# A change to a kernel

A Trainium2 kernel in Tile. Each change is traced through the code before it is run; then its result is given, and at the end why.

## The inputs

From the reference program:

~~~python
D_MODEL = 2048
BATCH = 1
SEQ = 256
DEPTH = 2
MIX_WIDTH = D_MODEL
GLA_HEADS = 8
GLA_DV = (MIX_WIDTH // 2) // GLA_HEADS
GLA_DK = GLA_DV // 2
GLA_GATE_RANK = 16
GLA_GATE_TAU = 16.0
GLA_CHUNK = 64
SB_HEADS = 8
SB_DH = (MIX_WIDTH // 2) // SB_HEADS
SB_BLOCK = 128
D_FF = 4 * D_MODEL
EPS = 1e-6
COL_SIZES = (
    GLA_HEADS * GLA_DK,
    GLA_HEADS * GLA_DK,
    GLA_HEADS * GLA_DV,
    GLA_HEADS * GLA_DV,
    GLA_GATE_RANK,
    SB_HEADS * SB_DH,
    SB_HEADS * SB_DH,
    SB_HEADS * SB_DH,
)
D_IN = sum(COL_SIZES)
COL_SPLITS = tuple(int(v) for v in np.cumsum(COL_SIZES)[:-1])
kernel_name = "hybrid_gla_stickbreaking_parallel_heads"
_drawn_inputs = setup_inputs
def setup_inputs(seed: int = 0) -> dict:
    key = jax.random.key(seed)
    ks = jax.random.split(key, 16)
    f32 = jnp.float32
    nrm = lambda k, shape, s: jax.random.normal(k, shape, f32) * s
    gain = lambda k, shape: 1.0 + 0.02 * jax.random.normal(k, shape, f32)
    return {
        "x": jax.random.normal(ks[0], (BATCH, SEQ, D_MODEL), f32),
        "attn_norm": gain(ks[1], (DEPTH, D_MODEL)),
        "w_in": nrm(ks[2], (DEPTH, D_MODEL, D_IN), D_MODEL ** -0.5),
        "w_gate_up": nrm(ks[3], (DEPTH, GLA_GATE_RANK, GLA_HEADS * GLA_DK), GLA_GATE_RANK ** -0.5),
        "b_gate": nrm(ks[4], (DEPTH, GLA_HEADS * GLA_DK), 0.1),
        "gla_out_norm": gain(ks[5], (DEPTH, GLA_DV)),
        "sb_q_norm": gain(ks[6], (DEPTH, SB_DH)),
        "sb_k_norm": gain(ks[7], (DEPTH, SB_DH)),
        "sb_out_norm": gain(ks[8], (DEPTH, SB_DH)),
        "w_o": nrm(ks[9], (DEPTH, MIX_WIDTH, D_MODEL), MIX_WIDTH ** -0.5),
        "mlp_norm": gain(ks[10], (DEPTH, D_MODEL)),
        "w_up": nrm(ks[11], (DEPTH, D_MODEL, D_FF), D_MODEL ** -0.5),
        "w_down": nrm(ks[12], (DEPTH, D_FF, D_MODEL), D_FF ** -0.5),
    }
def setup_inputs(seed=0):
    import zlib
    import numpy as np
    out = dict(_drawn_inputs(seed))
    spreads = {}
    factors = {'b_gate': 2.973,
     'gla_out_norm': 6.064,
     'sb_q_norm': 7.746,
     'sb_k_norm': 8.0,
     'sb_out_norm': 3.82}
    for name, (base, spread) in spreads.items():
        noise = np.random.default_rng([zlib.crc32(name.encode()), seed]).standard_normal(out[name].shape)
        drawn = base * np.exp(spread * noise) if base else spread * noise
        out[name] = __import__('jax').numpy.asarray(drawn.astype(out[name].dtype))
    for name, factor in factors.items():
        out[name] = (out[name] * factor).astype(out[name].dtype)
    return out
~~~

## The kernel

This version passes the check below. Parts that the changes do not touch are left out, as marked.

~~~python
import heapq
import math
from contextlib import ExitStack, nullcontext
import concourse.bass as bass
import concourse.tile as tile
from concourse import mybir
from concourse._compat import with_exitstack
from concourse.masks import make_identity
F32 = mybir.dt.float32
F32R = mybir.dt.float32r
BF16 = mybir.dt.bfloat16
AF = mybir.ActivationFunctionType
ALU = mybir.AluOpType
AX = mybir.AxisListType
P = 128
EPS = 1e-6
WARM0, WARM1 = 8, 6
DEPTH = 2
D = 2048
T = 256
NT = T // P
# ... lines 22 to 24 left out
DK = 64
DV = 128
CHUNK = 64
RANK = 16
GATE_TAU = 16.0
NEG = -1e30
C_GQ, C_GK, C_GV, C_GG = 0, 512, 1024, 2048
C_LR = 3072
C_SQ, C_SK, C_SV = 3088, 4112, 5136
class Plan:
    GAP = 0.06
    class Piece:
        def __init__(self, engine, length, fn, deps, lag):
            self.engine, self.length, self.fn, self.lag = engine, length, fn, lag
            self.deps = deps
            self.users = []
            for d in deps:
                d.users.append(self)
    def __init__(self):
        self.pieces = []
    def add(self, engine, length, fn, *deps, lag=0.0):
        flat = []
        for d in deps:
            flat.extend(d if isinstance(d, (list, tuple)) else [d])
        self.pieces.append(Plan.Piece(engine, length, fn, [d for d in flat if d], lag))
        return self.pieces[-1]
    def run(self):
        t = 0.0
        for p in self.pieces:
            if p.engine == "PE":
                p.due = t
                t += p.length
# ... lines 57 to 64 stand in the diff
        order, events, count = [], [], 0
        for p in self.pieces:
            if not p.deps:
                events.append((0.0, count, p))
                count += 1
        came = set()
        while events:
            now, _, p = heapq.heappop(events)
            if p is not None:
                if p.engine in ready:
                    heapq.heappush(ready[p.engine], (p.due, count, p))
                else:
                    came.add(p)
                count += 1
            for e in free:
                if free[e] > now + 1e-9:
                    continue
                if e in ready:
                    if not ready[e]:
                        continue
                    p = heapq.heappop(ready[e])[2]
                elif line[e] and line[e][0] in came:
                    p = line[e].pop(0)
# ... lines 88 to 124 left out
):
# ... lines 126 to 131 left out
    cpool = ctx.enter_context(tc.tile_pool(name="const", bufs=1, side="right"))
    xpool = ctx.enter_context(tc.tile_pool(name="resid", bufs=1, side="right"))
    apool = ctx.enter_context(tc.tile_pool(name="acts", bufs=19))
    ppool = ctx.enter_context(tc.tile_pool(name="parts", bufs=4))
    wpool = ctx.enter_context(tc.tile_pool(name="weights", bufs=3, side="right"))
# ... lines 137 to 140 left out
    def open_scope(space, **want):
        if space in scopes:
            scopes.pop(space).close()
        es = scopes[space] = ExitStack()
        for key, bufs in want.items():
            pools[key] = es.enter_context(
                tc.tile_pool(name=nm(key), bufs=bufs, reuse_waits="tile")
# ... lines 148 to 151 left out
    bpool = ctx.enter_context(
        tc.tile_pool(name="banks", bufs=1, space=PSUM, reuse_waits="tile")
    )
    turn_of = {"ps": 0, "acc": 0}
    def bank_tile(b, name):
        return bpool.tile([P, 512], F32, tag=f"b{b}", name=nm(name))
    def ps_tile():
        turn_of["ps"] += 1
        return bank_tile(4 + (turn_of["ps"] - 1) % 4, "ps")
    def acc_tile():
        turn_of["acc"] += 1
        b = 2 * ((turn_of["acc"] - 1) % 2)
# ... lines 164 to 170 stand in the diff
    def bank(m):
        return bank_tile((1, 6, 5, 7, 2, 4, 3, 8).index(m), f"m{m}_")
    open_scope("sbuf", att=1)
    def stat(n):
        return spool.tile([P, n], F32, tag=f"st{n}", name=nm("st"))
    def f32(ap):
        return ap.bitcast(F32)
    nc.scalar.preload_act_table_set("natural_log_exp_and_others")
    ident = cpool.tile([P, P], F32, name="ident")
    make_identity(nc, ident)
    ident16 = cpool.tile([P, P], BF16, name="ident16")
    mask16 = cpool.tile([P, P], BF16, name="mask16")
    tri = cpool.tile([P, P], F32R, name="tri")
    nones = cpool.tile([P, P], F32R, name="nones")
    gmask = cpool.tile([P, CHUNK], F32, name="gmask")
    reset = cpool.tile([P, T], F32, name="reset")
    kdz = {}
    def new_kdz():
        kdz["t"] = tmp("kdz", [P, 3, 512], bufs=1)
        nc.gpsimd.memset(kdz["t"], 0.0)
    def build_constants():
        nc.vector.tensor_copy(ident16, ident)
        nc.gpsimd.memset(mask16, 0.0)
        nc.gpsimd.affine_select(
            out=mask16, in_=mask16, compare_op=ALU.is_gt, fill=NEG,
            base=0, pattern=[[1, P]], channel_multiplier=-1,
        )
        tri_f, nones_f = tmp("t2", [P, P], bufs=4), tmp("t2", [P, P], bufs=4)
        nc.gpsimd.memset(tri_f, -1.0)
        nc.gpsimd.affine_select(
            out=tri_f, in_=tri_f, compare_op=ALU.is_ge, fill=0.0,
            base=0, pattern=[[-1, P]], channel_multiplier=1,
        )
        nc.vector.tensor_copy(tri, tri_f)
        nc.gpsimd.memset(nones_f, -1.0)
        nc.vector.tensor_copy(nones, nones_f)
        nc.gpsimd.memset(gmask, 1.0)
        for half in range(2):
            nc.gpsimd.affine_select(
                out=gmask[half * CHUNK : (half + 1) * CHUNK, :],
                in_=gmask[half * CHUNK : (half + 1) * CHUNK, :],
                compare_op=ALU.is_ge, fill=0.0,
                base=0, pattern=[[1, CHUNK]], channel_multiplier=-1,
            )
        nc.gpsimd.memset(reset, 1.0)
        nc.gpsimd.memset(
            reset.rearrange("p (n c) -> p n c", c=CHUNK)[:, :, 0:1], 0.0
        )
        new_kdz()
    NA = KT * DEPTH
    NB = NA + 4 * DEPTH
    graw = {}
    gcol = [cpool.tile([P, NA], F32, name="gcol_a"), cpool.tile([P, NB], F32, name="gcol_b")]
    cols = {}
    def load_gains(b, srcs):
        r = 0
        graw[b] = tmp("t2", [P, P], bufs=4)[: (NA, NB)[b]]
        for key, src, n in srcs:
            nc.sync.dma_start(
                graw[b][r : r + DEPTH * n, :], src.rearrange("l (k p) -> (l k) p", p=P)
# ... lines 231 to 233 left out
    def turn_gains(b):
        n = (NA, NB)[b]
        pg = ps_tile()
        nc.tensor.transpose(pg[:, :n], graw[b], ident[:n, :n])
        return nc.vector.tensor_copy(gcol[b], pg[:, :n]).ins
    def gain(key, l, k=0):
        b, r0, n = cols[key]
        c = r0 + l * n + k
        return gcol[b][:, c : c + 1]
    wg = cpool.tile([RANK + 1, 512], F32, name="wg")
    def load_gate_up(l):
        nc.sync.dma_start(wg[0:RANK], w_gate_up[l])
        nc.sync.dma_start(wg[RANK : RANK + 1], b_gate[l : l + 1, :])
    gqk = cpool.tile([P, DEPTH], F32, name="gqk")
    def load_small():
        load_gains(1, (
            ("sq", sb_q_norm, 1), ("sk", sb_k_norm, 1), ("mlp", mlp_norm, KT),
# ... lines 251 to 253 left out
    def finish_small():
        turn_gains(1)
        rq, rk = cols["sq"][1], cols["sk"][1]
        nc.vector.scalar_tensor_tensor(
            gqk, gcol[1][:, rq : rq + DEPTH], 1.0 / math.sqrt(DV),
            gcol[1][:, rk : rk + DEPTH], ALU.mult, ALU.mult,
        )
    xb = [xpool.tile([P, NT, 512], F32, name=f"xb{n}") for n in range(4)]
    xv = x.rearrange("b (t p) d -> p (b t) d", p=P)
    ov = out.rearrange("b (t p) d -> p (b t) d", p=P)
    def load_x(n, parts=1):
        w = 512 // parts
        for i in range(parts):
# ... lines 267 to 269 left out
    held = []
# ... lines 271 to 283 left out
    def inv_rms_parts(ss, n, width):
        v, y, t, t2, rr = stat(n), stat(n), stat(n), stat(n), stat(n)
        def mean():
            nc.vector.tensor_scalar(v, ss, 1.0 / width, EPS, ALU.mult, ALU.add)
        def root():
            nc.scalar.activation(y, v, AF.Ln)
            nc.scalar.activation(y, y, AF.Exp, scale=-0.5)
        def step():
            nc.vector.tensor_tensor(t, y, y, ALU.mult)
            nc.vector.scalar_tensor_tensor(t2, t, -0.5, v, ALU.mult, ALU.mult)
            nc.vector.scalar_tensor_tensor(rr, t2, 1.5, y, ALU.add, ALU.mult)
        return rr, (mean, root, step)
    def inv_rms(ss, n, width):
        rr, parts = inv_rms_parts(ss, n, width)
        for part in parts:
            part()
        return rr
    class Operand:
# ... lines 302 to 306 left out
            return self.t[i]
        def parts(self, k):
            t = self.t[k // 2]
# ... lines 310 to 317 stand in the diff
        def sums():
            a11, a21, a12, a22 = (t[:, k, r * P : (r + 1) * P] for k in range(2) for r in range(2))
            e.append(tmp("e", [P, 3, P], bufs=2))
            nc.vector.tensor_tensor(e[0][:, 2, :], a21, a11, ALU.subtract)
            nc.vector.tensor_tensor(a21, a21, a22, ALU.subtract)
            nc.vector.tensor_tensor(e[0][:, 0, :], a11, a21, ALU.subtract)
            nc.vector.tensor_tensor(e[0][:, 1, :], a12, e[0][:, 0, :], ALU.subtract)
        def high():
            if e:
                op.x[i] = tmp(tag, [P, 3, 2, P], F32R, bufs=3)
                todo.append((op.x[i], e[0]))
            todo.append((op.pair(i), t))
            for d, src in todo:
                nc.scalar.activation(d[:, :, 0, :], src, AF.Copy)
        def low():
            for d, src in todo:
                nc.vector.tensor_tensor(d[:, :, 1, :], src, f32(d[:, :, 0, :]), ALU.subtract)
        return sums, high, low
    def operand_parts(op, n, h2, key, l, place):
        i = 2 * n + h2
        got = []
        def turn():
            pt = place()
            for j in range(2):
                for tt in range(NT):
                    c = (2 * h2 + j) * P
                    nc.tensor.transpose(
                        pt[:, j * T + tt * P : j * T + (tt + 1) * P],
                        xb[n][:, tt, c : c + P], ident,
                    )
            got.extend((pt[:, j * T : (j + 1) * T], gain(key, l, 2 * i + j)) for j in range(2))
        def high():
            d = op.pair(i)
            for j, (src, g) in enumerate(got):
                his.append(
                    nc.scalar.activation(d[:, j, 0, :], src, AF.Copy, scale=g).ins
                )
        def low():
# ... lines 356 to 366 left out
    def norm_operand(op, n, key, l, sums=False):
        for h2 in range(2):
            turn, high, low, scaled = operand_parts(op, n, h2, key, l, ps_tile)
# ... lines 370 to 377 left out
        for tt in range(NT):
# ... lines 379 to 390 left out
        for _ in range(n):
            nc.tensor.transpose(pw[:, :P], ident, ident)
    def row_of(col):
        pb = ps_tile()
        for tt in range(NT):
# ... lines 396 to 398 left out
        row = tmp("row", [P, T], bufs=2)
        nc.vector.tensor_copy(row, pb[:, :T])
        return row
    def weight_parts(w2d, r0, c0, kt, width, fine=False, halves=1, order=lambda k: None):
        full = 2048 // kt
        raw = wpool.tile([P, kt, full], F32, tag="raw", name=nm("raw"))
        src = w2d[r0 : r0 + kt * P, c0 : c0 + width].rearrange("(k p) n -> p k n", p=P)
# ... lines 406 to 408 left out
        for s in range(2):
            hk = kt // 2
            hi = ppool.tile([P, hk, full], F32R, tag="whi", name=nm("whi"), bufs=4)
            lo = ppool.tile([P, hk, full], F32R, tag="wlo", name=nm("wlo"), bufs=4)
# ... lines 413 to 420 left out
                    newest["lo"] = nc.vector.tensor_tensor(
                        lo[:, q : q + step, :width], r, f32(h), ALU.subtract
                    ).ins
            yield hi, lo
    def unit(op, w2d, row0, c0, width, groups=(0, 1, 2, 3), hooks={}, fine=0, split=False, order=lambda i, k: None):
        acc = acc_tile()
        ng = len(groups)
        def mm(g, s, j, whi, wlo, tt):
            k = 4 * g + 2 * s + j
            first = g == groups[0] and s == 0 and j == 0
            last = g == groups[-1] and s == 1 and j == 1
# ... lines 432 to 445 left out
        for i, g in enumerate(groups):
            parts = ahead or prep(i)
            if (fine and not ahead) or (split and i == ng - 1):
                parts = list(parts)
# ... lines 450 to 465 left out
    def unit_t(op, w2d, c0):
        acc = acc_tile()
        for g in range(2):
            for s, (whi, wlo) in enumerate(weight_parts(w2d, 8 * g * P, c0, 8, 256)):
                for j in range(4):
                    k = 8 * g + 4 * s + j
                    xh, _ = op.parts(k)
# ... lines 473 to 504 left out
    def sb_qk(acc, c, nh, h0, rst, scale, dst, wait):
# ... lines 506 to 508 left out
        def part(tt):
            nc.scalar.activation(
                nat[:, tt, :w], acc[tt][:, c : c + w], AF.Copy, scale=rst[:, tt : tt + 1]
            )
            head_sums(ss[:, tt * nh : (tt + 1) * nh], nat[:, tt, :w], nh)
# ... lines 514 to 522 left out
        def turn(h):
            pt = ps_tile()
            for j in range(2):
                for tt in range(NT):
                    nc.tensor.transpose(
                        pt[:, j * T + tt * P : j * T + (tt + 1) * P],
                        nat[:, tt, (h + j) * P : (h + j + 1) * P], ident,
# ... lines 530 to 532 left out
            if scale is None:
                nc.vector.tensor_copy(d, s)
            else:
                nc.vector.tensor_scalar(d, s, scale, None, ALU.mult)
        for i, h in enumerate(range(0, nh, 2)):
            after(wait + i, lambda h=h: turn(h))
    def sb_scores(qT, kT, h):
        zA, zB = ps_tile(), ps_tile()
        for j in range(2):
            nc.tensor.matmul(
                zA[:, j * T : (j + 1) * T], kT[:, h + j, 0:P], qT[:, h + j, :],
                start=(j == 0), stop=False, skip_group_check=True,
            )
            nc.tensor.matmul(
                zB[:, j * P : (j + 1) * P], kT[:, h + j, P:T], qT[:, h + j, P:T],
                start=(j == 0), stop=False, skip_group_check=True,
            )
        for j in range(2):
            for o in (zA[:, j * T : j * T + P], zB[:, j * P : (j + 1) * P]):
                nc.tensor.matmul(
                    o, ident16, mask16, start=False, stop=(j == 1), skip_group_check=True
                )
        za, zb = zA, zB[:, :T]
        W = 3 * T
        a = tmp("ha", [P, W], bufs=1)
        nc.scalar.activation(a[:, : 2 * T], za, AF.Abs)
        nc.scalar.activation(a[:, 2 * T :], zb, AF.Abs)
        nc.scalar.activation(a, a, AF.Exp, scale=-1.0)
# ... lines 561 to 563 left out
        sph = tmp("hh", [P, W], F32R, bufs=1)
        spl = tmp("hl", [P, W], F32R, bufs=1)
        nc.scalar.activation(sph, a, AF.Copy)
        nc.vector.tensor_tensor(spl, a, f32(sph), ALU.subtract)
        return za, zb, sph, spl
    def sb_weights(za, zb, sph, spl):
        for part in (spl, sph):
            p0, p1 = part[:, : 2 * T], part[:, 2 * T :]
# ... lines 572 to 575 left out
            ):
                nc.tensor.matmul(
                    o, lhs, rhs, start=False, stop=(part is sph), skip_group_check=True
                )
        A = tmp("hA", [P, 3 * T], bufs=1)
# ... lines 581 to 596 left out
    def norm_pair(po, o=None):
# ... lines 598 to 616 left out
        for tt in range(NT):
# ... lines 618 to 626 left out
    load_x(0, parts=2)
# ... lines 628 to 631 left out
    for l in range(DEPTH):
# ... lines 633 to 635 left out
        if l == 0:
# ... lines 637 to 648 left out
            after(2, build_constants)
# ... lines 650 to 652 left out
                hT, wl, 0, C_SV, 512, hooks=hooks, fine=1,
                order=lambda i, k: his[4 * i + (3 if i else k)] if i or k else None,
            )
            v = tmp("v4", [P, NT, 512], bufs=2)
            after(3, lambda a=uv, b=v: values(a, b))
        else:
            open_scope("sbuf", att=1)
            new_kdz()
            load_gate_up(l)
            uv = unit(
                hT, wl, 0, C_SV, 512,
                hooks={(0, s): lambda n=2 + s: norm_operand(hT, n, "attn", l) for s in range(2)},
            )
            v = tmp("v4", [P, NT, 512], bufs=2)
            values(uv, v)
        def sb_heads(g, qT, kT, v, first):
            state = {}
            def scores(hp):
                state[hp] = sb_scores(qT, kT, 2 * hp)
                after(3, lambda: weights(hp))
            def weights(hp):
                state[hp] = sb_weights(*state[hp])
                after(1, lambda: outs(hp))
            def outs(hp):
                po = ps_tile()
                for j in range(2):
                    sb_out(po, j, state[hp], v, 2 * hp + j)
                o = norm_pair(po)
                after(3, lambda: to_operand(mixed, 4 + 2 * g + hp, o, gain("so", l)))
            for hp in range(2):
                after(first[hp], lambda hp=hp: scores(hp))
# ... lines 684 to 688 left out
        lr = tmp("lr", [P, NT, RANK], bufs=1)
        for tt in range(NT):
            nc.vector.tensor_scalar(
                lr[:, tt, :], ua[tt][:, :RANK], rst[:, tt : tt + 1], None, ALU.mult
            )
        qT = act_tile(F32)
        sb_qk(ua, RANK, 2, 0, rst, gqk[:, l : l + 1], qT, 5)
        gt = {}
        def gate_rows():
            lrT = tmp("lrT", [RANK + 1, T], bufs=1)
            nc.gpsimd.memset(lrT, 1.0)
            plr = ps_tile()
            for tt in range(NT):
                nc.tensor.transpose(plr[:RANK, tt * P : (tt + 1) * P], lr[:, tt, :], ident)
            nc.vector.tensor_copy(lrT[:RANK, :], plr[:RANK, :T])
            gt["row"] = row_of(rst)
            gt["lrT"] = lrT
        def gates(b):
            if b == 0:
                gt["e"] = [act_tile(F32) for _ in range(3)]
                gt["dec"] = tmp("dec", [P, 4, 4], bufs=1)
            eb, enb, ekd = gt["e"]
            pl = ps_tile()
            for e in range(2):
                ee = 2 * b + e
                nc.tensor.matmul(
                    pl[:, e * T : (e + 1) * T], wg[:, ee * P : (ee + 1) * P], gt["lrT"],
                    start=(e == 0), stop=True, skip_group_check=True,
                )
            a = tmp("t2", [P, 512], bufs=4)
            nc.scalar.activation(a, pl, AF.Abs)
            nc.scalar.activation(a, a, AF.Exp, scale=-1.0)
            nc.scalar.activation(a, a, AF.Ln, bias=1.0)
            nc.vector.scalar_tensor_tensor(a, pl, 0.0, a, ALU.min, ALU.subtract)
            bc = tmp("t2", [P, 512], bufs=4)
            for e in range(2):
                es = slice(e * T, (e + 1) * T)
                nc.vector.tensor_tensor_scan(
                    bc[:, es], reset, a[:, es], 0.0, ALU.mult, ALU.add
                )
            bs = slice(2 * b, 2 * b + 2)
            def fl(t):
                return t[:, bs, :].rearrange("p e t -> p (e t)")
            nc.scalar.activation(fl(eb), bc, AF.Exp, scale=1.0 / GATE_TAU)
            nc.scalar.activation(fl(enb), bc, AF.Exp, scale=-1.0 / GATE_TAU)
            bc3 = bc.rearrange("p (n c) -> p n c", c=CHUNK)
            nc.vector.tensor_tensor(
                a.rearrange("p (n c) -> p n c", c=CHUNK),
                bc3[:, :, CHUNK - 1 : CHUNK].to_broadcast([P, 8, CHUNK]), bc3, ALU.subtract,
            )
            nc.scalar.activation(fl(ekd), a, AF.Exp, scale=1.0 / GATE_TAU)
            nc.gpsimd.tensor_copy(
                gt["dec"][:, bs, :],
                eb[:, bs, :].rearrange("p e (n c) -> p e n c", c=CHUNK)[:, :, :, CHUNK - 1],
            )
            rb = gt["row"].unsqueeze(1).to_broadcast([P, 2, T])
            for t in (eb, enb, ekd):
                nc.gpsimd.tensor_tensor(t[:, bs, :], t[:, bs, :], rb, ALU.mult)
# ... lines 747 to 762 left out
        dec = gt["dec"]
        qz = []
        for b in range(2):
# ... lines 766 to 769 left out
            for half in range(2):
                ps = slice(half * DK, (half + 1) * DK)
                nc.vector.scalar_tensor_tensor(
                    z[ps, :, half, :], t[ps], DK ** -0.5,
                    eb[ps, 2 * b : 2 * b + 2, :], ALU.mult, ALU.mult,
                )
            qz.append(z)
        ke, kd = act_tile(F32), act_tile(F32)
        for b in range(2):
            t = join(unit_t(hT, wl, C_GK + b * 256))
            bs = slice(2 * b, 2 * b + 2)
            nc.vector.tensor_tensor(ke[:, bs, :], t, enb[:, bs, :], ALU.mult)
            nc.vector.tensor_tensor(kd[:, bs, :], t, ekd[:, bs, :], ALU.mult)
        def turn_k(tt):
            pk = ps_tile()
            for e in range(4):
                nc.tensor.transpose(
                    pk[:, e * P : (e + 1) * P], kd[:, e, tt * P : (tt + 1) * P], ident
                )
            for half in range(2 - tt):
                ps = slice(half * CHUNK, (half + 1) * CHUNK)
                nc.vector.tensor_copy(kdz["t"][ps, 2 * tt + half, :], pk[ps, :])
        for tt in range(NT):
            after(1 + tt, lambda tt=tt: turn_k(tt))
        ons = {}
        def gla_pair(e, v, vc):
# ... lines 796 to 816 stand in the diff
                ps = slice(half * CHUNK, (half + 1) * CHUNK)
                sl = slice(n * CHUNK, (n + 1) * CHUNK)
                nc.tensor.matmul(
                    psc[ps, tt * P : (tt + 1) * P], ke[:, e, sl],
                    qz[e // 2][:, e % 2, :, sl],
                    start=(tt == 0), stop=True, skip_group_check=True,
                )
            sc = tmp("t2", [P, 512], bufs=4)
            sc3 = sc.rearrange("p (b c) -> p b c", c=P)
            for half in range(2):
                ps = slice(half * CHUNK, (half + 1) * CHUNK)
                off = slice((1 - half) * CHUNK, (2 - half) * CHUNK)
                nc.gpsimd.memset(sc3[ps, :, off], 0.0)
                nc.vector.tensor_tensor(
                    sc3[ps, :, ps],
                    psc[ps, : 4 * CHUNK].rearrange("p (b c) -> p b c", c=CHUNK),
                    gmask[ps, :].unsqueeze(1).to_broadcast([CHUNK, 4, CHUNK]), ALU.mult,
                )
# ... lines 835 to 860 stand in the diff
        for g in range(2):
            v = values(unit(hT, wl, 0, C_GV + g * 512, 512), tmp("v4", [P, NT, 512], bufs=2))
            for hp in range(2):
                after(1 + 3 * hp, lambda e=2 * g + hp, v=v, c=hp * 2 * P: gla_pair(e, v, c))
        ug = unit(hT, wl, 0, C_GG, 512)
        assert not held
        open_scope("sbuf", mlp=1)
        hm = Operand()
        ssq = new_ssq()
        ssq2 = new_ssq()
# ... lines 871 to 876 stand in the diff
        def vector(dst, a, b, *deps, op=ALU.add):
            return add("DVE", V1, lambda: combine(dst(), a(), b(), op), *deps)
        units = [("g", 0, 0), ("o", 0, 0), ("o", 0, 1)]
        units += [(k, q, n2) for q in range(4) for k in ("up", "down") for n2 in range(2)]
        def pair_order(u):
            if units[u][0] != "o":
                return range(8), {j for j in range(8) if fast(j)}
            if units[u][2] == 0:
                return (4, 5, 6, 7, 0, 1, 2, 3), {0, 1}
# ... lines 886 to 898 stand in the diff
            tot = stat(NT)
            rr, (mean, root, step) = inv_rms_parts(tot, NT, D)
            def total():
                nc.vector.tensor_reduce(tot, ss, AX.X, ALU.add)
                mean()
            a = add("DVE", 0.3, total, sq)
            b = add("ACT", 0.6, root, a)
            return rr, add("DVE", 0.4, step, b)
        def made(f, got, tag_fast, first):
            box = []
            def part(k):
                if not box:
                    box.extend(f())
                box[k]()
            e = first
            if tag_fast:
                e = add("DVE", 1.25, lambda: part(0), first)
            b = add("ACT", A1 * (2 if tag_fast else 1), lambda: part(1), e)
            return add("DVE", 1.1 if tag_fast else V1, lambda: part(2), b)
        def turned(n, h2, m, op, key, ll, sums=False):
            turn, high, low, scaled = operand_parts(op, n, h2, key, ll, lambda: bank(m))
            i = 2 * n + h2
            a = add("PE", 4 * TR, turn, x_done[n], free[m])
# ... lines 922 to 930 left out
        def weights(u, i):
            kind, q, n2 = units[u]
            if kind == "g":
                src = wl[4 * i * P : (4 * i + 4) * P, C_GG + 512 : C_GG + 1024]
            elif kind == "o":
                src = w_o[l][2 * i * P : (2 * i + 2) * P, n2 * 1024 : (n2 + 1) * 1024]
            elif kind == "up":
                c0 = q * 2048 + n2 * 1024
                src = w_up[l][2 * i * P : (2 * i + 2) * P, c0 : c0 + 1024]
            else:
                r0 = q * 2048 + 2 * i * P
                src = w_down[l][r0 : r0 + 2 * P, n2 * 1024 : (n2 + 1) * 1024]
            return src.rearrange("(k p) n -> p k n", p=P)
        def load(u, i):
            box = []
            x = len(raws)
            def fn():
                if x % 4 == 0:
                    box.append(tmp("raw2", [P, 2, 1024], bufs=1))
                else:
                    box.append(wpool.tile([P, 2, 1024], F32, tag="raw", name=nm("raw")))
                dst = box[0]
                if units[u][0] == "g":
                    dst = dst.rearrange("p k (c n) -> p (k c) n", c=2)
                nc.sync.dma_start(dst, weights(u, i))
            readers = []
# ... lines 957 to 983 stand in the diff
        def steps(u, j, is_fast, r, ld, readers):
            kind, q, _ = units[u]
            op = {"g": hT_now, "o": mixed, "up": hm, "down": up.get(q)}[kind]
            def blk(k, tt, j=j):
                sl = slice(tt * P, (tt + 1) * P)
                return lambda: (op.t[j][:, k, 0, sl], op.t[j][:, k, 1, sl])
            if kind == "g":
                for s in range(2):
                    yield parts(
                        lambda s=s: r()[:, s, :].rearrange("p (c n) -> p c n", c=2),
                        readers, ld,
                    ), [(m, [(blk(k, tt, 2 * j + s), k) for k in range(2)])
                        for tt, m in enumerate((1, 6))]
# ... lines 997 to 1002 stand in the diff
                        lambda c=c: r()[:, :, c * 512 : (c + 1) * 512], readers, ld
                    ), [(m, [(blk(k, tt), k) for k in range(2)]) for tt, m in enumerate(ms)]
                return
            box = {}
            def row(k):
# ... lines 1008 to 1010 left out
            def first():
                box["13"] = tmp("ts", [P, 2, 512], bufs=1)
                ends = r().rearrange("p k (c n) -> p (k c) n", c=2)[:, ::3, :]
                combine(box["13"], ends, b12().unsqueeze(1).to_broadcast([P, 2, 512]))
            def fourth():
                box["4"] = tmp("t4", [P, 512], bufs=1)
                combine(box["4"], b12(), r()[:, 1, :512])
            t13 = add("DVE", V2, first, ld, sums13[-1] if sums13 else [])
            t2 = vector(b12, lambda: box["13"][:, 0, :], lambda: r()[:, 1, 512:], t13)
            t4 = add("DVE", V1, fourth, t2, sums4[-1] if sums4 else [])
            readers.extend((t13, t2, t4))
            sums13.append([])
            sums4.append([])
            yield parts(lambda: row(1), readers, ld), [
                (2, [(blk(1, 0), 0)]), (3, [(ext(1), 1)]),
# ... lines 1026 to 1035 left out
        def product(m, blocks, box, begin, end):
            if begin:
                banks[m] = bank(m)
            for i, (a, c) in enumerate(blocks):
                ah, al = a()
                h, lo = box["h"][:, c], box["l"][:, c]
# ... lines 1042 to 1047 left out
        def down_tail(u):
            kind, q, n2 = units[u]
            end = kind == "down" and q == 3 and l + 1 == DEPTH
# ... lines 1051 to 1076 left out
            def half(c, p):
# ... lines 1078 to 1086 left out
        def up_tail(u):
# ... lines 1088 to 1104 left out
            def half(h, p):
                box["r", h] = []
                for tt, m in enumerate(((2, 4), (3, 8))[h]):
# ... lines 1108 to 1110 left out
                    def relu(tt=tt):
                        nc.scalar.activation(
                            box[h][:, tt, :], box[h][:, tt, :], AF.Relu,
                            scale=rr[:, tt : tt + 1],
                        )
                    box["r", h].append(add("ACT", A1, relu, a, rr_done))
            def turn(h):
                _, q, n2 = units[u]
# ... lines 1119 to 1148 left out
        def gate(g):
# ... lines 1150 to 1169 left out
            for hp in range(2):
# ... lines 1171 to 1190 left out
                def high(e=e, box=box):
# ... lines 1192 to 1194 left out
                def low(e=e, box=box):
# ... lines 1196 to 1204 left out
        def turn_gated():
            g, cost, turn, a, m, e, high, low, scaled, box = turns.pop(0)
# ... lines 1207 to 1211 left out
            else:
                b = add("ACT", A1, high, p)
                done["o", 0, e] = add("DVE", 0.7, low, b)
                free[m] = [b, done["o", 0, e]]
        def gate_copies(g, src, ready):
            def copy(tt):
                if tt == 0:
                    gates_t[g] = act_tile(F32, (P, NT, 512))
                nc.scalar.activation(
                    gates_t[g][:, tt, :], src(tt), AF.Copy, scale=rst[:, tt : tt + 1]
                )
            for tt in range(NT):
                gate_done[g, tt] = add(
                    "ACT", A1, lambda tt=tt: copy(tt), ready(tt), gate_done.get((g, 0))
                )
            gate(g)
        def g_tail(p):
            gate_copies(1, lambda tt: banks[(1, 6)[tt]], lambda tt: p[(1, 6)[tt]])
            for tt, m in enumerate((1, 6)):
                free[m] = [gate_done[1, tt]]
        for m in (5, 7, 1, 6, 2, 4, 3, 8):
            free[m] = []
# ... lines 1234 to 1240 stand in the diff
                tails[u] = (up_tail if kind == "up" else down_tail)(u)
            begun, p, k = set(), {}, 0
            lasts = [j for j in order if j in quick][-1]
            for j in range(4) if kind == "g" else order:
                final = j == (3 if kind == "g" else order[-1])
                r, ld, readers = load(u, j)
                for (box, h, lo), prods in steps(u, j, j in quick, r, ld, readers):
                    ready = done.get((kind, q, j))
                    for m, blocks in prods:
# ... lines 1250 to 1265 stand in the diff
                        turn_gated()
                    if k < 2 and was and was[0] == "up":
                        tails[u - 1][2](k)
                    if k < 2 and was == ("o", 0, 0) or was == ("o", 0, 1) and k < 2:
                        n = 2 * was[2] + k
                        for h2 in range(2):
                            done["up", 0, 2 * n + h2] = turned(
                                n, h2, ((5, 7), (1, 6))[k][h2], hm, "mlp", l, sums=True
                            )
# ... lines 1275 to 1282 stand in the diff
            if kind == "g":
                g_tail(p)
            if kind == "o" and n2 == 1:
                rr, rr_done = norm_end([squares(n, ssq) for n in range(4)], ssq)
        if l + 1 < DEPTH:
            st["rst"], _ = norm_end([squares(n, ssq2) for n in range(4)], ssq2)
        with tc.manual_schedule(engines=MANUAL):
# ... lines 1290 to 1295 left out
def build(shapes):
# ... lines 1297 to 1301 left out
    for name in _INS:
        shape, dtype = shapes[name]
        args.append(
            nc.dram_tensor(
# ... lines 1306 to 1308 left out
    for i, (shape, dtype) in enumerate(_OUTS):
        dt = _mybir.dt.from_np(_np.dtype(dtype))
        args.append(nc.dram_tensor(f"out_{i}_dram", shape, dt, kind="ExternalOutput").ap())
# ... lines 1312 to 1321 left out
~~~

## The check

Each version is built for the chip and then run in the instruction-level simulator with its race detector on. The run must end, and the outputs must be finite and agree with the reference within bounds. A version can fail by a data race, a semaphore race, a deadlock, NaN or inf, wrong values, a read of memory that it has not written, or a refusal by the build. The simulator fills memory that was never written with NaN and refuses most reads of bytes that still belong to an earlier tile. Tile gives a tile its slot at its first write; tiles of one tag take their slots in the order in which the code first writes them, while other ready work may be reordered; a deadlock over slots is found when the kernel is built. The race detector takes semaphore waits and drains, with what follows from them, as order. Queue order serves between TensorE's matmuls and transposes, except in the row-tile case below; on another engine it does not order a compute instruction's write after an earlier compute instruction's read, whatever the distance. It also counts as data races, when nothing orders them, two engines on one PSUM bank and 32-partition quadrant, reads included; two matmuls from different row tiles of one tiling mode into one bank and quadrant; and two Pool instructions in which different Q7 cores both read or both write the same 16 partitions, the cores being counted from each operand's start partition. A wait on an engine's compute instruction covers its earlier compute instructions. Most reads of SBUF or PSUM bytes last written under another tensor's name are refused, padding included.

## Change 1, to the kernel above

~~~diff
--- before.py
+++ after.py
@@ -57,8 +57,8 @@
         for p in reversed(self.pieces):
             if p.engine != "PE":
                 p.due = min([u.due for u in p.users], default=t) - p.length - p.lag - self.GAP
-        line = {e: [p for p in self.pieces if p.engine == e] for e in ("PE", "SP")}
-        free = dict.fromkeys(("PE", "SP", "DVE", "ACT"), 0.0)
+        line = {e: [p for p in self.pieces if p.engine == e] for e in ("PE", "SP", "POOL")}
+        free = dict.fromkeys(("PE", "SP", "POOL", "DVE", "ACT"), 0.0)
         left = {p: len(p.deps) for p in self.pieces}
         at = dict.fromkeys(self.pieces, 0.0)
         ready = {"DVE": [], "ACT": []}
@@ -164,7 +164,10 @@
         return [bank_tile(b, "acc"), bank_tile(b + 1, "acc")]
     ATT = ("v4", "lr", "lrT", "ha", "hh", "hl", "hA", "on", "dec", "S", "kdz", "row", "bc")
     MLP = ("whi5", "wlo5", "sxh", "sx", "ts", "t4", "raw2")
-    MANUAL = {mybir.EngineType.PE, mybir.EngineType.DVE, mybir.EngineType.Activation}
+    MANUAL = {
+        mybir.EngineType.PE, mybir.EngineType.DVE, mybir.EngineType.Activation,
+        mybir.EngineType.Pool,
+    }
     def tmp(tag, shape, dt=F32, bufs=2):
         pool = pools["att"] if tag in ATT else pools["mlp"] if tag in MLP else tpool
         return pool.tile(list(shape), dt, tag=tag, name=nm(tag), bufs=bufs)
@@ -310,8 +313,9 @@
             return t[:, k % 2, 0, :], t[:, k % 2, 1, :]
         def both(self, k):
             return self.t[k // 2][:, k % 2].rearrange("p a t -> p (a t)")
+    KINDS = "DFPFFDFP"
     def fast(i):
-        return i in (1, 3, 5)
+        return KINDS[i] == "F"
     def forms(op, i, t, tag):
         e = []
         todo = []
@@ -796,21 +800,20 @@
             pu = ps_tile()
             S = tmp("S", [P, 3, P], bufs=3)
             for n in range(3):
-                u = pu[:, n * P : (n + 1) * P]
                 for half in range(2):
                     ps = slice(half * DK, (half + 1) * DK)
                     nc.tensor.matmul(
-                        u[ps, :], kdz["t"][:, n, e * P + half * DK : e * P + (half + 1) * DK],
+                        pu[ps, n * P : (n + 1) * P],
+                        kdz["t"][:, n, e * P + half * DK : e * P + (half + 1) * DK],
                         v[:, n // 2, vc + half * P : vc + (half + 1) * P],
                         start=(n == 0), stop=True, skip_group_check=True,
                     )
-                if n == 0:
-                    nc.vector.tensor_copy(S[:, 0, :], u)
-                else:
-                    nc.vector.scalar_tensor_tensor(
-                        S[:, n, :], S[:, n - 1, :], dec[:, e, n : n + 1], u,
-                        ALU.mult, ALU.add,
-                    )
+            nc.vector.tensor_copy(S[:, 0, :], pu[:, :P])
+            for n in range(1, 3):
+                nc.vector.scalar_tensor_tensor(
+                    S[:, n, :], S[:, n - 1, :], dec[:, e, n : n + 1],
+                    pu[:, n * P : (n + 1) * P], ALU.mult, ALU.add,
+                )
             psc = ps_tile()
             for n in range(4):
                 tt, half = divmod(n, 2)
@@ -835,26 +838,22 @@
             after(2, lambda: gla_out(e, v, vc, S, sc))
         def gla_out(e, v, vc, S, sc):
             po = ps_tile()
-            first = True
-            for j in range(2):
-                for tt in range(NT):
-                    o = po[:, (2 * j + tt) * P : (2 * j + tt + 1) * P]
-                    nc.tensor.matmul(
-                        o, sc[:, (2 * tt + j) * P : (2 * tt + j + 1) * P],
-                        v[:, tt, vc + j * P : vc + (j + 1) * P],
-                        start=first, stop=False, skip_group_check=True,
-                    )
-                    first = False
-                    for half in range(2):
-                        n = 2 * tt + half
-                        if n == 0:
-                            continue
-                        c0 = n * CHUNK
-                        ps = slice(half * CHUNK, (half + 1) * CHUNK)
-                        nc.tensor.matmul(
-                            o[ps, :], qz[e // 2][:, e % 2, j, c0 : c0 + CHUNK], S[:, n - 1, :],
-                            start=False, stop=(half == 1), skip_group_check=True,
-                        )
+            def block(j, tt):
+                return po[:, (2 * j + tt) * P : (2 * j + tt + 1) * P]
+            for i, (tt, j) in enumerate((tt, j) for tt in range(NT) for j in range(2)):
+                nc.tensor.matmul(
+                    block(j, tt), sc[:, (2 * tt + j) * P : (2 * tt + j + 1) * P],
+                    v[:, tt, vc + j * P : vc + (j + 1) * P],
+                    start=(i == 0), stop=False, skip_group_check=True,
+                )
+            for n, j in ((1, 0), (2, 0), (1, 1), (2, 1), (3, 0), (3, 1)):
+                tt, half = divmod(n, 2)
+                ps = slice(half * CHUNK, (half + 1) * CHUNK)
+                nc.tensor.matmul(
+                    block(j, tt)[ps, :],
+                    qz[e // 2][:, e % 2, j, n * CHUNK : (n + 1) * CHUNK], S[:, n - 1, :],
+                    start=False, stop=(half == 1), skip_group_check=True,
+                )
             if e % 2 == 0:
                 ons["t", e // 2] = act_tile(F32, (P, 2, 512))
             ons[e] = norm_pair(po, ons["t", e // 2][:, e % 2, :])
@@ -871,6 +870,7 @@
         plan = Plan()
         add = plan.add
         MM, TR, V2, V1, A2, A1 = 0.227, 0.108, 1.15, 0.61, 1.0, 0.55
+        ADD, ADD_LAG = 1.3, 4.5
         RING, RAWS = 5, 4
         def combine(dst, a, b, op=ALU.add):
             nc.vector.tensor_tensor(dst, a, b, op)
@@ -886,13 +886,12 @@
             return (4, 5, 6, 0, 7, 1, 2, 3), {0, 1}
         banks = {}
         free = {}
-        whi, wlo, raws = [], [], []
+        used, raws = [], []
         up, done = {}, {}
         x_done = {}
         for _ in range(RING):
             p = add("PE", 12 * MM, None)
-            whi.append([p])
-            wlo.append([p])
+            used.append([p])
         def squares(n, ss):
             return add("ACT", 2 * A1, lambda: norm_squares(n, ss), x_done[n])
         def norm_end(sq, ss):
@@ -957,27 +956,33 @@
             piece = add("SP", 2.9, fn, raws[x - RAWS] if x >= RAWS else [], lag=4.6)
             raws.append(readers)
             return (lambda: box[0]), piece, readers
-        def parts(src, readers, deps, n=2):
+        def parts(src, readers, deps, n=2, again=None):
             box = {}
-            i = len(whi)
+            i = len(used)
             def part(tag):
                 if i % RING == 0:
                     return tmp(tag + "5", [P, 2, 512], F32R, bufs=1)
                 return ppool.tile([P, 2, 512], F32R, tag=tag, name=nm(tag), bufs=RING - 1)
             def high():
-                box["h"] = part("whi")
+                box["h"], box["l"] = part("whi"), part("wlo")
                 nc.scalar.activation(box["h"][:, :n], src(), AF.Copy)
             def low():
-                box["l"] = part("wlo")
                 nc.vector.tensor_tensor(
                     box["l"][:, :n], src(), f32(box["h"][:, :n]), ALU.subtract
                 )
-            h = add("ACT", A2 if n == 2 else A1, high, deps, whi[i - RING], last.get("h"))
-            lo = add("DVE", V2 if n == 2 else V1, low, h, wlo[i - RING], last.get("l"))
-            last.update(h=h, l=lo)
-            whi.append([lo])
-            wlo.append([])
-            readers.extend((h, lo))
+            def negated():
+                nc.scalar.activation(box["l"], f32(box["h"]), AF.Copy, scale=-1.0)
+            def added():
+                nc.gpsimd.dma_start(box["l"], again, accum_op=ALU.add)
+            h = add("ACT", A2 if n == 2 else A1, high, deps, used[i - RING], last.get("h"))
+            last["h"] = h
+            readers.append(h)
+            if again is None:
+                lo = add("DVE", V2 if n == 2 else V1, low, h)
+                readers.append(lo)
+            else:
+                lo = add("POOL", ADD, added, add("ACT", A2, negated, h), lag=ADD_LAG)
+            used.append([lo])
             return box, h, lo
         last = {}
         sums13, sums4 = [], []
@@ -997,6 +1002,20 @@
                 return
             def ext(i):
                 return lambda: (op.x[j][:, i, 0, :], op.x[j][:, i, 1, :])
+            if kind != "o" and KINDS[j] == "D":
+                src = weights(u, j)
+                for k in range(2):
+                    made_of = parts(
+                        lambda k=k: r()[:, k, :].rearrange("p (c n) -> p c n", c=2),
+                        readers, ld, again=src[:, k, :].rearrange("p (c n) -> p c n", c=2),
+                    )
+                    if k == 0:
+                        made_of[0]["more"] = True
+                    yield made_of, [
+                        (m, [(blk(k, tt), c)])
+                        for c, ms in enumerate(((2, 4), (3, 8))) for tt, m in enumerate(ms)
+                    ]
+                return
             if not is_fast:
                 for c, ms in ((0, (2, 4)), (1, (3, 8))):
                     yield parts(
@@ -1234,7 +1253,7 @@
         hT_now, hT = hT, Operand()
         rr = rr_done = None
         gates_t, gate_done, turns, tails = {}, {}, [], {}
-        gate_copies(0, lambda tt: ug[tt], lambda tt: whi[RING - 1][0])
+        gate_copies(0, lambda tt: ug[tt], lambda tt: used[RING - 1][0])
         for u, (kind, q, n2) in enumerate(units):
             order, quick = pair_order(u)
             if kind != "g":
@@ -1250,16 +1269,17 @@
                         begin = m not in begun
                         if kind == "g":
                             end = final and k == 7
+                        elif m in (2, 4, 3, 8):
+                            end = final and "more" not in box
                         else:
-                            end = final if m in (2, 4, 3, 8) else j == lasts
+                            end = j == lasts
                         begun.add(m)
                         p[m] = add(
                             "PE", 3 * MM * len(blocks),
                             lambda a=(m, blocks, box, begin, end): product(*a),
                             h, lo, ready, free[m] if begin else [],
                         )
-                    whi[-1].append(p[m])
-                    wlo[-1].append(p[m])
+                        used[-1].append(p[m])
                     was = units[u - 1] if u else None
                     if kind == "g" and k == 4 or kind == "o" and n2 == 0 and k == 5:
                         turn_gated()
@@ -1275,8 +1295,10 @@
                     if u + 1 == len(units) and k < 2 and l + 1 < DEPTH:
                         for h2 in range(2):
                             turned(k, h2, ((5, 7), (1, 6))[k][h2], hT, "attn", l + 1)
-                    if final and kind != "g":
-                        tails[u][1](k % 2, p)
+                    if final and kind != "g" and "more" not in box:
+                        for c, m in enumerate((2, 3)):
+                            if m in [x for x, _ in prods]:
+                                tails[u][1](c, p)
                     k += 1
                 if j == lasts and kind != "g":
                     tails[u][0](p)
~~~

### Trace

1. The diff in order.
 - `Plan.run`: `line` and `free` gain "POOL".
 - `MANUAL`: gains `mybir.EngineType.Pool`.
 - `KINDS = "DFPFFDFP"`; `fast(i)` now tests `KINDS[i] == "F"`. For `hm` and `up[q]` it decides which operand pairs get `op.x[i]`.
 - `gla_pair`: the matmuls into `pu` are issued first, then the DVE recurrence into `S`.
 - `gla_out`: all four score matmuls into `po`, then six state matmuls.
 - `ADD`, `ADD_LAG` constants; `used` replaces `whi`/`wlo`.
 - `parts`: both tiles are taken in `high`; an `again` path makes `wlo` by an ACT negation and a Pool accumulating DMA.
 - `steps`: a "D" branch for up and down units, banks 2, 4, 3, 8.
 - `gate_copies` dependency, the end flags, `used[-1].append`, and tail calls by bank.

2. Plan with POOL. In the event loop `if e in ready` is false for POOL, so `elif line[e] and line[e][0] in came` serves it, as for SP. `free` has the key. The printed lines need nothing more, and the POOL pieces are added in the order of their `parts` calls.

3. `gla_pair`. Does delaying the copies lose a bit state? For n=0, half 0 writes partitions 0-63 with start, half 1 writes 64-127 with start. Per the Trainium skill's PSUM page, the cleared region is the bank by written quadrants, so half 1 clears only quadrants 2 and 3. For n=1 and n=2, start is False on fresh columns with clear bits, hence overwrite. Three blocks then hold the products for the three n. `S[:,0]` copies block 0, then n=1 and n=2 use `S[:, n-1]`. The values are as before, and DVE now reads the bank after all PE writes, by tracked dependence.

4. `gla_out`. Order is (tt,j) = (0,0),(0,1),(1,0),(1,1); only the first has start and it covers all 128 partitions, clearing the whole bank. The other three overwrite with clear bits and set them. State matmuls: (1,0),(2,0),(1,1),(2,1),(3,0),(3,1). For n=1, tt=0 half=1, partitions 64-127, `S[:,0]`; n=2 gives tt=1 half=0, `S[:,1]`; n=3 half=1, `S[:,2]`. Each finds its bits set and adds. The contraction is 128 rows, so there is one row tile. The old loop had the same six terms. Closed.

5. The accumulating DMA. Is it legal and does it produce the low part? `nc.gpsimd.dma_start(box["l"], again, accum_op=ALU.add)`: accumulate and cast both need SWDGE per the Trainium skill's DMA page, and this is the Pool queue. The destination is `[P,2,512]`; `again` is `src[:, k, :]`, `[P,1024]`, split into `[P,2,512]`. `negated` writes -h over the full tile before it, and the DMA adds w from DRAM, giving w-h. Each element is named once. For up, `weights(u, j)` is the same slice `load(u, j)` brings, so h and w match. The negation precedes the DMA through the tile's access history. Products wait on `h, lo`. No unwritten bytes are read.

6. Raw tile in the D branch. `readers` holds only h, since the low part no longer reads raw. `r()` is read by `high` alone. Two `parts` calls, k=0 and k=1, cover both rows. Blocks are `(blk(k, tt), c)` for c=0 with banks 2, 4 and c=1 with 3, 8: row k of the weights against row k of the operand, column half c. Correct indexing.

7. Ring of `whi`/`wlo`. i%5==0 uses "whi5"/"wlo5", the others four slots. h(i) depends on `used[i-5]`, which holds the low piece and the products. Dropping `last["l"]` allows low pieces to swap; at most five indices i-4..i are live, one of them a multiple of five, so four remain for four slots. Whether a swap happens depends on the plan's times; a free slot exists at the count in either case.

8. End flags. `order` for up/down is `range(8)`, j=7 is "P", so `final` is never a D pair; it yields c=0 with banks (2,4), then c=1 with (3,8). The tail loop calls c=0 when m=2 is in prods and c=1 when m=3 is. `lasts` is 6. Banks 5, 7, 1, 6 end there and `tails[u][0](p)` follows. Consistent.

9. `fast`. The old set was {1,3,5}: three indices. The new string by index is 0 D, 1 F, 2 P, 3 F, 4 F, 5 D, 6 F, 7 P, so the set is {1,3,4,6}: four indices. `pair_order` gives `{j for j in range(8) if fast(j)}` as quick for up and down, and `ext` reads `op.x[j][:, i, 0, :]` for each. The tile comes from `forms`: `op.x[i] = tmp(tag, [P, 3, 2, P], F32R, bufs=3)`. This line is unchanged: three slots in the tag.

10. Can one of the four go before the fourth is written? Take `hm`. Its pairs are made by `turned(n, h2, ..., hm, "mlp", l, sums=True)` for n=0..3, i=0..7, and each is consumed by every up unit: (up,0,0), (up,0,1), (up,1,0) ... (up,3,1), since `op = {... "up": hm ...}`. First writes: x[1], x[3], x[4] take the three slots. x[6] needs a fourth. x[1] is released only after its last reader, the j=1 products of unit (up,3,1). The PE order runs unit (up,0,0) with j=6 far earlier, and those products read x[6]. Thus ACT's write of x[6] waits on PE products of (up,3,1), which follow on the in-order PE queue the j=6 products of (up,0,0), which wait on x[6]. A cycle. The manual schedule on PE, ACT and DVE does not allow reordering around it.

11. Could the tag differ per index, giving more room? The tag is a parameter, and callers' lines are partly left out. The names in `MLP` include "sxh" and "sx", and the former exact fit of three indices to `bufs=3` matches one tag per operand. The down operand `up[q]` has the same shape: four tiles all live until the second down unit's products, j=1 of (down,q,1) coming after j=6 of (down,q,0). The same cycle arises there.

12. Weighing. The GLA reorder and DMA add hold on the printed lines. The riskiest new access otherwise is the Pool accumulate into `wlo`, ordered by tile history. The four fast pairs against three slots form a cycle on every schedule, met when the build allocates slots, before anything is simulated. The forecast is a deadlock; the residue of doubt is the left-out callers that pass `tag`.

Verdict before the run: it deadlocks (chance of passing: 12 in 100).

### Result

The version deadlocked.

~~~text
DeadlockException: Deadlock detected!
Tile raw2_788_3976 (needed by I-3977, InstDMACopy from kernel.py::954) is waiting for a slot of tag 'raw2' of pool 'mlp_516' (bufs=1); all of that tag's slots are held by raw2_721_3674.
Tile raw_794_3996 (needed by I-3997, InstDMACopy from kernel.py::954) is waiting for a slot of tag 'raw' of pool 'weights' (bufs=3); all of that tag's slots are held by raw_745_3785, raw_768_3869, raw_774_3909.
Tile sxh_781_3944 (needed by I-3946, InstActivation from kernel.py::335) is waiting for a slot of tag 'sxh' of pool 'mlp_516' (bufs=3); all of that tag's slots are held by sxh_676_3459, sxh_681_3479, sxh_754_3823.
If the tiles on a line above must be live at the same time, raise bufs= for their tag or give some of them another tag.
  line 1341, in kernel: nc = build({n: (arrays[f"in_{n}_dram"].shape, arrays[f"in_{n}_dram"].dtype) for n in _INS})
  line 1334, in build: with tile.TileContext(nc) as tc:
~~~

## Trying a fix

Steps 9 and 10 found this fault. The message's fourth tile, `sxh_781_3944`, waits for `bufs=3`, held by `sxh_676_3459`, `sxh_681_3479` and `sxh_754_3823`; both raw lines likely follow. A repair must match count to slots; making index 4 "P" takes no SBUF.

~~~diff
--- before.py
+++ after.py
@@ -314,5 +314,5 @@
         def both(self, k):
             return self.t[k // 2][:, k % 2].rearrange("p a t -> p (a t)")
-    KINDS = "DFPFFDFP"
+    KINDS = "DFPFPDFP"
     def fast(i):
         return KINDS[i] == "F"
~~~

The fast set becomes {1, 3, 6}, three tiles for three slots, in `hm` and each `up[q]`. Index 4 takes the plain branch, as before the change. The D pairs stay 0 and 5, `lasts` stays 6 and the final pair 7, so the end flags hold. No pool grows. The first deadlock may have hidden a fault in the new Pool path: the accumulating DMA into F32R, or the order of slots in the ring. That is the main doubt. Chance of passing: 77 in 100.

The patched version passed the check.

The pass confirms that three fast pairs fit `bufs=3`. The run also takes in the Pool path that the forecast doubted, though not on a chip. The patch cures the fault and adds no order, but gives up one of the four fast pairs: index 4 is again the plain pair it was before the change. That the raw lines followed is borne out. `bufs=3` in `forms` is still a number apart from `KINDS`, so another "F" would bring the fault back.

## Why change 1 failed

The deciding rule is that a tag needs a slot for each tile that must be live at once, as the message's advice on `bufs=` implies, and that a tile keeps its slot until its last access. `hm` serves all eight `up` units, so its fast tiles all live together. Before the change, `fast` chose exactly as many pairs as `op.x[i] = tmp(tag, [P, 3, 2, P], F32R, bufs=3)` has slots. `KINDS = "DFPFFDFP"` chooses four, so the tile of pair 6 waits for a slot that comes free only in the last `up` unit, and the first `up` unit, which is earlier on the PE queue, waits for that tile.

On a chip. The build stops while the instructions are being ordered, so no program exists and nothing reaches a chip.

The trace in hindsight. The forecast was right. Step 9 found the fourth fast index, and step 10 decided the case by following its tile to the PE products on an in-order queue; the message agrees. Step 11 rested on left-out callers when it took one tag per operand; the message fits that for tag `sxh`. Its second cycle, on the `up[q]` operand, is not in the message and was not shown by a run. The failed build could not answer the doubts on the PSUM order in steps 3 and 4, the accumulating DMA in step 5 and the ring in step 7. The patched version keeps that code unchanged and passed the check with it.

To carry over. When a change alters which indices of an operand get an extra tile, count the indices selected and compare with the `bufs` of that tag. If there are more, check for each tile beyond `bufs` whether some earlier tile of the tag can have its last access without waiting, by a dependence or by queue order, for work that needs the new tile.
